# A change to a kernel

A Trainium2 kernel in raw Bass. Each change is traced through the code before it is run; then its result is given, and at the end why.

## The inputs

From the reference program:

~~~python
D_MODEL = 1024
BATCH = 1
SEQ = 256
DEPTH = 1
CHUNK = 64
D_MIX = D_MODEL
GM_GROUPS = 8
GM_GROUP_DIM = 64
GM_WIDTH = GM_GROUPS * GM_GROUP_DIM
GM_BLOCK = 128
DN_HEADS = 4
DN_HEAD_DIM = 128
DN_WIDTH = DN_HEADS * DN_HEAD_DIM
DN_CONV = 4
D_IN = 2 * GM_WIDTH + 4 * DN_WIDTH + 2 * DN_HEADS
D_FF = 2816
EPS = 1e-6
DEPTH_2 = 2
HEAD_DIM = 64
FOX_HEADS = 8
FOX_WIDTH = FOX_HEADS * HEAD_DIM
POOL_GROUPS = 4
POOL_WINDOWS = (2, 4, 8, 16)
POOL_WIDTH = D_MODEL - FOX_WIDTH
POOL_GROUP_DIM = POOL_WIDTH // POOL_GROUPS
Q_BLOCK = 128
IN_COLS = 4 * FOX_WIDTH + FOX_HEADS + POOL_WIDTH
SPLITS = (FOX_WIDTH, 2 * FOX_WIDTH, 3 * FOX_WIDTH, 4 * FOX_WIDTH, 4 * FOX_WIDTH + FOX_HEADS)
RWKV_HEADS = D_MODEL // HEAD_DIM
DECAY_LORA = 64
AAA_LORA = 64
MV_LORA = 32
GATE_LORA = 160
D_FF_2 = -(-(8 * D_MODEL) // (3 * 256)) * 256
RMS_EPS = 1e-6
GN_EPS = 64e-5
N_EVEN = (DEPTH_2 + 1) // 2
N_ODD = DEPTH_2 // 2
_drawn_inputs = setup_inputs
def setup_inputs(seed=0):
    out = dict(first_inputs(seed))
    for name, value in second_inputs(seed + 1).items():
        if name != "x":
            out[name + "_2"] = value
    return out
def setup_inputs(seed=0):
    import zlib
    import numpy as np
    out = dict(_drawn_inputs(seed))
    spreads = {}
    factors = {'gm_ln_b': 6.432,
     'hy_q_gain_2': 4.054,
     'hy_k_gain_2': 4.273,
     'rw_k_k_2': 6.054,
     'rw_ln_b_2': 6.831}
    for name, (base, spread) in spreads.items():
        noise = np.random.default_rng([zlib.crc32(name.encode()), seed]).standard_normal(out[name].shape)
        drawn = base * np.exp(spread * noise) if base else spread * noise
        out[name] = __import__('jax').numpy.asarray(drawn.astype(out[name].dtype))
    for name, factor in factors.items():
        out[name] = (out[name] * factor).astype(out[name].dtype)
    return out
~~~

## The kernel

This version passes the check below. Parts that the changes do not touch are left out, as marked.

~~~python
from contextlib import ExitStack
import numpy as np
import concourse.bass as bass
from concourse import mybir
P = 128
TOK = 256
TT = TOK // P
D = 1024
KT = D // P
FF = 2816
GROUPS = FF // 256
CHUNK_COLS = 2048
RAW = 3
SPLIT = 3
# ... lines 15 to 25 left out
def stream_plan(stages):
    names = []
    for s in stages:
        if s[0] == "ffn":
            names += ffn_chunks(s[1])
        if s[0] == "mix1":
            names += [("w_in", 0, j) for j in MIX1_ORDER] + [("w_out", 0, j) for j in range(4)]
        if s[0] == "fox":
            names += [("hy_w_in", 0, j) for j in FOX_ORDER] + [("hy_w_out", 0, j) for j in range(4)]
# ... lines 35 to 41 stand in the diff
    [("rw_o", 0, j) for j in range(4)]
# ... lines 43 to 118 left out
VEC_AT = {}
_n = 0
for _name, _w in VEC:
    VEC_AT[_name] = _n
    _n += _w
VEC_COLS = _n
# ... lines 125 to 135 left out
def build(nc, stream, consts, vectors, x_in, rows, kept_x, out):
    names = stream_plan(STAGES)
    CH = {name: c for c, name in enumerate(names)}
    NCH = len(names)
    ctx = ExitStack()
    with ctx:
# ... lines 142 to 148 left out
        hhi = sb("hhi", [P, KT, TOK], F32R)
        hlo = sb("hlo", [P, KT, TOK], F32R)
# ... lines 151 to 154 left out
        vec = sb("vec", [P, VEC_COLS])
        stat = sb("stat", [P, 64])
        ARENA = 23360
        arena = sb("arena", [P, ARENA])
        psum = ctx.enter_context(nc.psum_tensor("psum", [P, 8, 512], F32))
        def const(name, n=P):
            return con[:, CONST_AT[name]:CONST_AT[name] + n]
        def area(at, *shape):
            n = int(np.prod(shape))
            assert at + n <= ARENA, (at, shape)
            v = arena[:, at:at + n]
            if len(shape) == 2:
                v = v.rearrange("p (a b) -> p a b", a=shape[0])
            if len(shape) == 3:
                v = v.rearrange("p (a b c) -> p a b c", a=shape[0], b=shape[1])
            return v
# ... lines 171 to 174 left out
        S = {}
        def s(name):
            if name not in S:
                S[name] = sem(name)
            return S[name]
# ... lines 180 to 185 left out
        high_made, low_made, chunk_used = S["high_made"], S["low_made"], S["chunk_used"]
# ... lines 187 to 196 left out
        def high(eng, c, i=None):
            loaded, used, slot = 16 * (c // RAW + 1), c - SPLIT + 1, c % SPLIT
# ... lines 199 to 213 left out
        class Highs:
            def __init__(self, eng):
                self.eng, self.next = eng, 0
            def upto(self, c):
                while self.next <= min(c, NCH - 1):
                    high(self.eng, self.next)
                    self.next += 1
        def three_passes(out, w_hi, w_lo, h_hi, h_lo, weights_stand, start, stop):
# ... lines 222 to 224 left out
                return nc.tensor.matmul(out, w_lo, h_hi, start=False, stop=stop)
# ... lines 226 to 240 stand in the diff
                    mm = three_passes(psum[:, bank, m * 256:m * 256 + n], whi[w], wlo[w], hi[t], lo[t],
                                      False, k == 0, k == KT - 1)
            return mm
        NORMS = ["ffn1_norm", "mix_norm", "ffn2_norm", "mix_norm_2a", "ffn_norm_2a", "mix_norm_2b", "ffn_norm_2b"]
        def norm_scalar(eng, n, last_use, stage):
# ... lines 246 to 258 left out
            for b in range(4):
                eng.wait_ge(S["turned"], 4 * n + b + 1)
                for k in (2 * b, 2 * b + 1):
                    nc.scalar.activation(hhi[:, k, :], psum[:, b, (k % 2) * 256:(k % 2) * 256 + 256], ACT.Copy,
                                         scale=vec[:, gain + k:gain + k + 1]).then_inc(S["h_high"], 1)
# ... lines 264 to 289 left out
                        mm = nc.tensor.transpose(psum[:, b, at:at + P], xn[:, m, k * P:(k + 1) * P], const("ident"))
# ... lines 291 to 399 left out
        LEVELS = (2, 4, 8, 16, 32)
        for n_ in ("inv_start", "inv_turned", "inv_copied", "inv_x", "inv_masked", "inv_summed", "inv_updated"):
            s(n_)
        INV = {k: S[k] for k in S if k.startswith("inv_")}
        def inverse_start(steps, LT, TTr, op):
            for g in range(2):
                steps(nc.vector.tensor_tensor(TTr[g], LT[g], four(const("level1")), ALU.mult))
                nc.vector.tensor_tensor(TTr[g], four(const("ident")), TTr[g], op).then_inc(INV["inv_start"], 1)
        def inverse_level_vector(eng, u, n, T, TTr, X, op):
            for g in range(2):
                eng.wait_ge(INV["inv_x"], 10 * u + 2 * n + g + 1)
                nc.vector.tensor_tensor(X[g], bank4(2 * g), four(const(f"level{LEVELS[n]}")), ALU.mult)\
                    .then_inc(INV["inv_masked"], 1)
            for g in range(2):
                eng.wait_ge(INV["inv_summed"], 10 * u + 2 * n + g + 1)
                if n < len(LEVELS) - 1:
                    nc.vector.tensor_tensor(T[g], T[g], bank4(2 * g), op)
                nc.vector.tensor_tensor(TTr[g], TTr[g], bank4(2 * g + 1), op).then_inc(INV["inv_updated"], 1)
        def inverse_scalar(eng, u, T):
            for g in range(2):
                eng.wait_ge(INV["inv_turned"], 2 * u + g + 1)
                nc.scalar.activation(T[g], bank4(2 * g), ACT.Copy).then_inc(INV["inv_copied"], 1)
        def inverse_turn_tensor(eng, u, TTr):
            for g in range(2):
                eng.wait_ge(INV["inv_start"], 2 * u + g + 1)
                for h in range(4):
                    mm = nc.tensor.transpose(bank4(2 * g)[:, h, :], TTr[g][:, h, :], const("ident"))
                mm.then_inc(INV["inv_turned"], 1)
        def inverse_x_tensor(eng, u, n, LT, T):
            for g in range(2):
                if n:
                    eng.wait_ge(INV["inv_updated"], 10 * u + 2 * (n - 1) + g + 1)
                else:
                    eng.wait_ge(INV["inv_copied"], 2 * u + g + 1)
                for h in range(4):
                    mm = nc.tensor.matmul(bank4(2 * g)[:, h, :], LT[g][:, h, :], T[g][:, h, :], start=True, stop=True)
                mm.then_inc(INV["inv_x"], 1)
        def inverse_tx_tensor(eng, u, n, TTr, X):
            for g in range(2):
                eng.wait_ge(INV["inv_masked"], 10 * u + 2 * n + g + 1)
                if n < len(LEVELS) - 1:
                    for h in range(4):
                        nc.tensor.matmul(bank4(2 * g)[:, h, :], TTr[g][:, h, :], X[g][:, h, :], start=True, stop=True)
                for h in range(4):
                    mm = nc.tensor.matmul(bank4(2 * g + 1)[:, h, :], X[g][:, h, :], TTr[g][:, h, :], start=True, stop=True)
                mm.then_inc(INV["inv_summed"], 1)
        def four(m):
            return m.rearrange("p (a n) -> p a n", a=1).broadcast_to((P, 4, m.shape[1]))
        def bank4(b):
            return psum[:, b, :].rearrange("p (a n) -> p a n", a=4)
        def bank2(b):
            return psum[:, b, :].rearrange("p (a n) -> p a n", a=2)
        bank_read = {6: s("bank_read6"), 7: s("bank_read7")}
        PROJ = {}
# ... lines 454 to 457 left out
        def proj_bank(name):
            return 6 + PROJ[name] % 2
        def project(eng, name, form, **kw):
            c, q = CH[name], PROJ[name]
            eng.wait_ge(low_made, c + 1)
# ... lines 463 to 468 stand in the diff
            return ins.then_inc(bank_read[proj_bank(name)], 1)
        def add_out(eng, kind):
            for j in range(4):
# ... lines 472 to 474 left out
                nc.vector.tensor_tensor(xs, xs, bank2(6 + j % 2), ALU.add).then_inc(x_ready, 1)
        def out_tensor(eng, kind, ready, count):
            eng.wait_ge(ready, count)
            for j in range(4):
                c = CH[(kind, 0, j)]
                eng.wait_ge(low_made, c + 1)
                if j < 2:
                    eng.wait_ge(bank_read[6 + j], sum(1 for n_, q_ in PROJ.items() if CH[n_] < c and q_ % 2 == j))
                else:
                    eng.wait_ge(x_ready, x_base[kind] + j - 1)
                tokens_out(c % SPLIT, 6 + j % 2).then_inc(chunk_used, 1)
        cin = area(0, 12, 260)
        sq = area(3120, 8, 256)
        rs = area(5168, 8, 256)
        Dm = [area(0 + 512 * g, 4, P) for g in range(2)]
        LTm = [area(1024 + 512 * g, 4, P) for g in range(2)]
        ATm = [area(2048 + 512 * g, 4, P) for g in range(2)]
# ... lines 492 to 498 stand in the diff
        zg = area(12336, 2, 512)
        va = area(13360, 2, 512)
        yraw = area(14384, 4, 256)
# ... lines 502 to 512 left out
        dnn = area(22832, P)
        alog = area(22960, 8)
        ba_y, ba_abs, ba_beta, ba_g, ba_l = (sm[:, 8 * k:8 * k + 8] for k in range(5))
        ex = sm[:, 40:72].rearrange("p (m k h) -> p m k h", m=2, k=4)
        neg_eg = sm[:, 72:80]
        bd = sm[:, 80:88]
# ... lines 519 to 523 left out
        orr = sm[:, 136:144]
# ... lines 525 to 530 stand in the diff
            eng.wait_ge(x_ready, 4 * stage)
# ... lines 532 to 535 left out
            eng.dma_start(dnn, rows["dn_norm"].partition_broadcast(P)).then_inc(s("m1_loaded"), 16)
# ... lines 537 to 557 left out
            def silu(j, order):
                t = QKV[j]
                eng.wait_ge(s("m1_conv"), order + 1)
                nc.scalar.activation(qkv[:, t:t + 2, :], qkv[:, t:t + 2, :], ACT.Silu).then_inc(s("m1_silu"), 1)
# ... lines 562 to 608 stand in the diff
                if c:
                    eng.wait_ge(s("m1_o"), c)
# ... lines 611 to 623 stand in the diff
                nc.scalar.activation(hhi[:, 4 + 2 * b:6 + 2 * b, :], bank2(b), ACT.Copy).then_inc(s("m1_yhi"), 1)
            for j in range(4):
                highs.upto(CH[("w_out", 0, j)] + 3)
        def mix1_vector(eng, st):
            norm_vector(eng, norm_of[st])
            steps = Steps(eng, "dve_step")
            eng.wait_ge(chunk_used, CH[("w_in", 0, 12)] + 1)
            eng.wait_ge(s("m1_loaded"), 96)
            nc.vector.tensor_tensor(mh(ba_y), bank2(proj_bank(("w_in", 0, 12)))[:, :, 4:8],
                                    alog[:, 4:8].rearrange("p (a h) -> p a h", a=1).broadcast_to((P, 2, 4)), ALU.add)\
# ... lines 634 to 639 left out
            nc.vector.scalar_tensor_tensor(out=mh(ba_g), in0=mh(spl), scalar=-1.0,
                                           in1=ealog.rearrange("p (a h) -> p a h", a=1).broadcast_to((P, 2, 4)),
                                           op0=ALU.mult, op1=ALU.mult).then_inc(s("m1_g"), 1)
# ... lines 643 to 645 left out
            for b in range(2):
# ... lines 647 to 677 stand in the diff
                steps(nc.vector.tensor_scalar(va[:, m, :], va[:, m, :], mv[:, 2 * m:2 * m + 1], lnr[:, 2 + m:3 + m],
                                              ALU.subtract, ALU.mult))
            for k, op in enumerate((ALU.mult, ALU.add)):
                ins = nc.vector.tensor_tensor(va, va, lnp[:, k:k + 1, :].broadcast_to((P, 2, 512)), op)
# ... lines 682 to 723 stand in the diff
                eng.wait_ge(s("m1_ks"), c + 1)
# ... lines 725 to 737 left out
                eng.wait_ge(s("m1_opsum"), c + 1)
# ... lines 739 to 744 stand in the diff
                    .then_inc(s("m1_osum"), 1)
            eng.wait_ge(s("m1_oroot"), 1)
            steps(nc.vector.reciprocal(orr, ort))
            for m in range(2):
                o4 = Om[:, m, :].rearrange("p (h d) -> p h d", h=4)
                steps(nc.vector.tensor_tensor(o4, o4, over(orr[:, 4 * m:4 * m + 4]), ALU.mult))
                nc.vector.tensor_tensor(Om[:, m, :], Om[:, m, :], zg[:, m, :], ALU.mult).then_inc(s("m1_on"), 1)
            eng.wait_ge(s("m1_yhi"), 1)
            nc.vector.tensor_tensor(hlo[:, 0:4, :], yraw, hhi[:, 0:4, :].bitcast(F32), ALU.subtract).then_inc(s("m1_ylo"), 1)
            for b in range(2):
                eng.wait_ge(S["m1_yhi"], b + 2)
                nc.vector.tensor_tensor(hlo[:, 4 + 2 * b:6 + 2 * b, :], bank2(b), hhi[:, 4 + 2 * b:6 + 2 * b, :].bitcast(F32),
                                        ALU.subtract).then_inc(s("m1_ylo"), 1)
            add_out(eng, "w_out")
        def mix1_tensor(eng, st):
            norm_tensor(eng, norm_of[st])
            eng.wait_ge(s("m1_loaded"), 96)
            for b in range(2):
                for g in range(4):
                    mm = nc.tensor.transpose(bank4(4 + b)[:, g, :], ws[:, 4 * b + g, :], const("ident"))
# ... lines 765 to 780 stand in the diff
                for k, mat in enumerate(("upto", "after", "chunk0", "chunk1")):
# ... lines 782 to 804 stand in the diff
                for h in range(4):
# ... lines 806 to 828 stand in the diff
                for h in range(4):
                    nc.tensor.matmul(bank4(0)[:, h, :], qkv[:, 4 + h, tok], Sm[:, h, :], start=True, stop=True)
# ... lines 831 to 842 stand in the diff
                                              Wb[:, c % 2, h * P:(h + 1) * P], start=True, stop=True)
# ... lines 844 to 966 left out
            steps = Steps(eng, "dve_step")
# ... lines 968 to 1095 left out
                    mm = nc.tensor.transpose(bank4(2 + u % 2)[:, k, :], FP[:, u % 2, k * P:(k + 1) * P], const("ident"))
# ... lines 1097 to 1118 left out
        kk = ar[:, 0, :, :]
        rr = ar[:, 1, :, :]
# ... lines 1121 to 1123 left out
        vt = area(10240, 2, D)
# ... lines 1125 to 1133 left out
        AK = [[f[:, 1024 * g:1024 * g + 1024].rearrange("p (a s n) -> p a s n", a=4, s=2) for g in range(2)] for f in ak_flat]
        RB = [[raw[:, 1, 1024 * i_ + 512 * g:1024 * i_ + 512 * g + 512].rearrange("p (a n) -> p a n", a=4)
               for g in range(2)] for i_ in range(2)]
        TT7 = [[area(at + 512 * g, 4, P) for g in range(2)] for at in (13312, 19456)]
# ... lines 1138 to 1140 left out
        U7, R7 = (raw[:, 2, 512 * i_:512 * i_ + 512].rearrange("p (a n) -> p a n", a=4) for i_ in range(2))
        STREAM_STOPS = CH.get(("rw_o", 0, 2))
        Z = area(21504, 8, P)
# ... lines 1144 to 1154 left out
        V_AT = lambda name, k: vec[:, VEC_AT[name] + k:VEC_AT[name] + k + 1]
# ... lines 1156 to 1172 left out
        def rwkv_scalar(eng, highs, st):
# ... lines 1174 to 1215 left out
            def root(b):
                eng.wait_ge(s("rw_sums"), b + 1)
                nc.scalar.activation(roots[:, 2 * b:2 * b + 2, :], bank2(b), ACT.Sqrt).then_inc(s("rw_root"), 1)
# ... lines 1219 to 1258 left out
            eng.wait_ge(s("x_kept"), 16)
# ... lines 1260 to 1266 stand in the diff
                nc.scalar.activation(U7[r], bank4(5)[r], ACT.Copy).then_inc(s("rw_ub"), 1)
            def copy_y(w, hh):
                m, q = PASSES[w]
                eng.wait_ge(s("rw_ysum"), 2 * w + hh + 1)
                r = slice(hh * 64, hh * 64 + 64)
                nc.scalar.activation(Y[r, m, q * 512:(q + 1) * 512], psum[r, 7, :], ACT.Copy).then_inc(s("rw_y"), 1)
# ... lines 1273 to 1309 left out
            steps = Steps(eng, "dve_step")
# ... lines 1311 to 1413 left out
                        nc.vector.tensor_tensor(LT7[g][:, k, :], bank2(b % 4)[:, :, 0:P], two("before", P), ALU.mult)
                        nc.vector.tensor_tensor(RB[w % 2][g][:, k, :], bank2(b % 4)[:, :, P:2 * P], two("upto", P), ALU.mult)\
# ... lines 1416 to 1484 left out
        def rwkv_tensor(eng, st):
# ... lines 1486 to 1512 left out
            def square_sums(b):
                eng.wait_ge(s("rw_sq"), b + 1)
                nc.tensor.matmul(psum[:, b, :], const("same64"), roots[:, 2 * b:2 * b + 2, :], start=True, stop=True)\
                    .then_inc(s("rw_sums"), 1)
# ... lines 1517 to 1548 left out
                        mm = nc.tensor.transpose(bank4(4 * m + b)[:, k, :], bkT[m][:, b // 2, 4 * (b % 2) + k, :], const("ident"))
                    mm.then_inc(s("rw_bkturned"), 1)
            def scores(w):
                m, q = PASSES[w]
                tok = slice(m * P, (m + 1) * P)
                if w:
                    eng.wait_ge(INV["inv_updated"], 10 * (w + inv0["rwkv"]))
                for b in range(8):
                    g, src, half = b // 4, (aa, kx)[(b // 2) % 2], b % 2
# ... lines 1558 to 1562 left out
                    for k in range(2):
                        t = 4 * q + 2 * half + k
                        mm = nc.tensor.matmul(bank2(b % 4)[:, k, :], src[r, t, tok], ar[r, :, t, tok], start=True, stop=True)
# ... lines 1566 to 1595 stand in the diff
                        t = 4 * q + k
                        nc.tensor.matmul(bank4(6)[:, k, :], bk[m][r, 0, t * P:(t + 1) * P], U7[r, k, :], start=True, stop=False)
                        mm = nc.tensor.matmul(bank4(6)[:, k, :], bk[m][r, 1, t * P:(t + 1) * P], vt[r, m, t * P:(t + 1) * P],
                                              start=False, stop=True)
                    mm.then_inc(s("rw_zsum"), 1)
# ... lines 1601 to 1612 stand in the diff
                if w:
# ... lines 1614 to 1766 left out
~~~

## The check

Each version is built for the chip and then run in the instruction-level simulator with its race detector on. The run must end, and the outputs must be finite and agree with the reference within bounds. A version can fail by a data race, a semaphore race, a deadlock, NaN or inf, wrong values, a read of memory that it has not written, or a refusal by the build. The simulator fills memory that was never written with NaN and refuses most reads of bytes that still belong to an earlier tile.

## Change 1, to the kernel above

~~~diff
--- before.py
+++ after.py
@@ -35,7 +35,7 @@
         if s[0] == "rwkv":
             names += RWKV_ORDER
     return names
-MIX1_ORDER = [12, 6, 7, 4, 5, 8, 9, 10, 11, 2, 3, 0, 1]
+MIX1_ORDER = [12, 6, 7, 4, 5, 8, 9, 2, 3, 0, 1, 10, 11]
 FOX_ORDER = [8, 0, 1, 2, 3, 4, 5, 9, 10, 6, 7]
 RWKV_ORDER = [("lora", 0, 0), ("lora", 0, 1)] + [("rw", 0, j) for j in (4, 5, 6, 7, 0, 1, 2, 3, 8, 9, 10, 11)] + \
     [("lora", 0, 2)] + \
@@ -226,15 +226,15 @@
             nc.tensor.matmul(out, h_hi, w_hi, start=start, stop=False)
             nc.tensor.matmul(out, h_hi, w_lo, start=False, stop=False)
             return nc.tensor.matmul(out, h_lo, w_hi, start=False, stop=stop)
-        def columns_out(slot, bank, hi=hhi, lo=hlo):
-            for j in range(2):
+        def columns_out(slot, bank, hi=hhi, lo=hlo, halves=(0, 1)):
+            for j in halves:
                 for k in range(KT):
                     w = (slice(None), slot, slice(k * 256 + j * P, k * 256 + j * P + P))
                     mm = three_passes(psum[:, bank, j * 256:(j + 1) * 256], whi[w], wlo[w], hi[:, k, :], lo[:, k, :],
                                       True, k == 0, k == KT - 1)
             return mm
-        def tokens_out(slot, bank, hi=hhi, lo=hlo, n=256):
-            for m in range(TT):
+        def tokens_out(slot, bank, hi=hhi, lo=hlo, n=256, halves=(0, 1)):
+            for m in halves:
                 for k in range(KT):
                     w = (slice(None), slot, slice(k * 256, k * 256 + n))
                     t = (slice(None), k, slice(m * P, m * P + P))
@@ -463,6 +463,14 @@
             if q >= 2:
                 eng.wait_ge(bank_read[6 + q % 2], q // 2)
             form(c % SPLIT, 6 + q % 2, **kw).then_inc(chunk_used, 1)
+        def project_half(eng, name, form, half):
+            c, q = CH[name], PROJ[name]
+            if half == 0:
+                eng.wait_ge(low_made, c + 1)
+                eng.wait_ge(bank_read[6 + q % 2], q // 2)
+            mm = form(c % SPLIT, 6 + q % 2, halves=(half,))
+            if half == 1:
+                mm.then_inc(chunk_used, 1)
         def projected(eng, name):
             eng.wait_ge(chunk_used, CH[name] + 1)
         def read(ins, name):
@@ -492,7 +500,7 @@
         Tm = [area(3072 + 512 * g, 4, P) for g in range(2)]
         TTm = [area(4096 + 512 * g, 4, P) for g in range(2)]
         Xm = [area(5120 + 512 * g, 4, P) for g in range(2)]
-        ngB = Xm
+        ngB = [area(21296 + 512 * g, 4, P) for g in range(2)]
         qkv = area(7216, 12, 256)
         ktok = area(10288, 2, 512)
         vtok = area(11312, 2, 512)
@@ -525,6 +533,8 @@
         ealog = sm[:, 144:148]
         spl = sm[:, 152:160]
         mh = lambda v: v.rearrange("p (m h) -> p m h", m=2)
+        KV_BANKS = (2, 3, 4, 0)
+        DLOG_BANKS = (1, 5)
         QKV = {6: 4, 7: 6, 4: 0, 5: 2, 8: 8, 9: 10}
         def mix1_scalar(eng, highs, st):
             n, stage = norm_of[st], STAGES.index(st)
@@ -562,47 +572,43 @@
                 if t < 8:
                     eng.wait_ge(S["m1_silu"], order + 1)
                     nc.scalar.activation(sq[:, t:t + 2, :], qkv[:, t:t + 2, :], ACT.Square).then_inc(s("m1_sq"), 1)
+            def root(b, count):
+                eng.wait_ge(s("m1_sums"), count)
+                nc.scalar.activation(rs[:, 2 * b:2 * b + 2, :], bank2(b), ACT.Sqrt, scale=float(P) if b < 2 else 1.0,
+                                     bias=stat[:, 61:62] if b < 2 else stat[:, 63:64]).then_inc(s("m1_root"), 1)
             for order, j in enumerate((6, 7, 4, 5, 8, 9)):
                 conv_in(j)
                 if order:
                     silu((6, 7, 4, 5, 8, 9)[order - 1], order - 1)
+                if j == 5:
+                    root(2, 1)
+                    root(3, 2)
             silu(9, 5)
-            for j in (10, 11):
+            root(0, 3)
+            root(1, 4)
+            eng.wait_ge(s("m1_gsums"), 1)
+            nc.scalar.activation(ex, psum[:, 5, 0:32].rearrange("p (m k h) -> p m k h", m=2, k=4), ACT.Exp)\
+                .then_inc(s("m1_ex"), 1)
+            def gelu(j, to):
                 name = ("w_in", 0, j)
                 highs.upto(CH[name] + 2)
                 projected(eng, name)
-                zc = zg[:, :, (j - 10) * 256:(j - 10) * 256 + 256]
-                nc.scalar.activation(zc, bank2(proj_bank(name)), ACT.Silu).then_inc(bank_read[proj_bank(name)], 1)
-            for j in (2, 3):
-                name = ("w_in", 0, j)
-                highs.upto(CH[name] + 2)
-                projected(eng, name)
-                nc.scalar.activation(va[:, :, (j - 2) * 256:(j - 2) * 256 + 256], bank2(proj_bank(name)),
-                                     ACT.Gelu_apprx_tanh).then_inc(bank_read[proj_bank(name)], 1)
-            for j in (0, 1):
-                name = ("w_in", 0, j)
-                highs.upto(CH[name] + 2)
-                projected(eng, name)
-                nc.scalar.activation(yraw[:, 2 * j:2 * j + 2, :], bank2(proj_bank(name)),
-                                     ACT.Gelu_apprx_tanh).then_inc(bank_read[proj_bank(name)], 1)
-            highs.upto(CH[("w_in", 0, 1)] + 3)
-            for b in range(4):
-                eng.wait_ge(s("m1_sums"), b + 1)
-                nc.scalar.activation(rs[:, 2 * b:2 * b + 2, :], bank2(b), ACT.Sqrt, scale=float(P) if b < 2 else 1.0,
-                                     bias=stat[:, 61:62] if b < 2 else stat[:, 63:64]).then_inc(s("m1_root"), 1)
+                read(nc.scalar.activation(to, bank2(proj_bank(name)), ACT.Gelu_apprx_tanh), name)
+                highs.upto(CH[name] + 3)
+            gelu(2, va[:, :, 0:256])
+            for k, dst in enumerate((ktok[:, 0, :], ktok[:, 1, :], vtok[:, 0, :], vtok[:, 1, :])):
+                eng.wait_ge(s("m1_kvturned"), k + 1)
+                nc.scalar.activation(dst, psum[:, KV_BANKS[k], :], ACT.Copy).then_inc(s("m1_kvtok"), 1)
+            for m in range(2):
+                eng.wait_ge(s("m1_dlog"), m + 1)
+                nc.scalar.activation(Dm[m], Dm[m], ACT.Exp).then_inc(s("m1_dexp"), 1)
+            gelu(3, va[:, :, 256:512])
+            inverse_scalar(eng, 0, Tm)
+            gelu(0, yraw[:, 0:2, :])
             eng.wait_ge(s("m1_var"), 1)
             nc.scalar.activation(lnr[:, 0:2], mv.rearrange("p (m k) -> p m k", m=2)[:, :, 1], ACT.Sqrt,
                                  bias=stat[:, 63:64]).then_inc(s("m1_lnroot"), 1)
-            for k, dst in enumerate((ktok[:, 0, :], ktok[:, 1, :], vtok[:, 0, :], vtok[:, 1, :])):
-                eng.wait_ge(s("m1_kvturned"), k + 1)
-                nc.scalar.activation(dst, psum[:, k, :], ACT.Copy).then_inc(s("m1_kvtok"), 1)
-            eng.wait_ge(s("m1_gsums"), 1)
-            nc.scalar.activation(ex, psum[:, 5, 0:32].rearrange("p (m k h) -> p m k h", m=2, k=4), ACT.Exp)\
-                .then_inc(s("m1_ex"), 1)
-            for m in range(2):
-                eng.wait_ge(s("m1_dlog"), m + 1)
-                nc.scalar.activation(Dm[m], Dm[m], ACT.Exp).then_inc(s("m1_dexp"), 1)
-            inverse_scalar(eng, 0, Tm)
+            gelu(1, yraw[:, 2:4, :])
             for c in range(4):
                 r = slice((c % 2) * 64, (c % 2) * 64 + 64)
                 eng.wait_ge(s("m1_ks"), c + 1)
@@ -611,13 +617,20 @@
                 for h in range(4):
                     nc.scalar.activation(OQ[r, h, :], psum[r, 1, h * P:(h + 1) * P], ACT.Copy,
                                          scale=ex[r, c // 2, 0, h:h + 1]).then_inc(s("m1_oq"), 1)
+                if c % 2:
+                    j = 10 + c // 2
+                    name = ("w_in", 0, j)
+                    projected(eng, name)
+                    zc = zg[:, :, (j - 10) * 256:(j - 10) * 256 + 256]
+                    read(nc.scalar.activation(zc, bank2(proj_bank(name)), ACT.Silu), name)
+                    highs.upto(CH[name] + 3)
             for m in range(2):
                 eng.wait_ge(s("m1_o"), 2 * m + 2)
                 nc.scalar.activation(osq[:, m, :], Om[:, m, :], ACT.Square).then_inc(s("m1_osq"), 1)
             eng.wait_ge(s("m1_osum"), 2)
             nc.scalar.activation(ort, osum, ACT.Sqrt, scale=1.0 / P, bias=stat[:, 63:64]).then_inc(s("m1_oroot"), 1)
             eng.wait_ge(s("m1_gated"), 2)
-            eng.wait_ge(chunk_used, CH[("w_in", 0, 1)] + 1)
+            eng.wait_ge(chunk_used, CH[("w_in", 0, 11)] + 1)
             nc.scalar.activation(hhi[:, 0:4, :], yraw, ACT.Copy).then_inc(s("m1_yhi"), 1)
             for b in range(2):
                 eng.wait_ge(s("m1_oturned"), b + 1)
@@ -647,31 +660,73 @@
                 eng.wait_ge(s("m1_wturned"), b + 1)
                 nc.vector.tensor_tensor(wsT[:, 4 * b:4 * b + 4, :], bank4(4 + b), four(const("gm_mask")), ALU.mult)\
                     .then_inc(s("m1_wsT"), 1)
-            for order, j in enumerate((6, 7, 4, 5, 8, 9)):
+            eng.wait_ge(S["m1_g"], 1)
+            for m in range(2):
+                nc.vector.tensor_scalar(ngB[m], mh(ba_g)[:, m, :].rearrange("p (h a) -> p h a", a=1).broadcast_to((P, 4, P)),
+                                        -1.0, None, ALU.mult).then_inc(s("m1_ngB"), 1)
+            def conv(j):
                 name = ("w_in", 0, j)
                 eng.wait_ge(bank_read[proj_bank(name)], PROJ[name] // 2 + 1)
-                for t in (QKV[j], QKV[j] + 1):
-                    w = lambda k: vec[:, VEC_AT["conv"] + 12 * k + t:VEC_AT["conv"] + 12 * k + t + 1]
-                    steps(nc.vector.tensor_scalar(qkv[:, t, :], cin[:, t, 3:259], w(3), None, ALU.mult))
-                    for k in (2, 1, 0):
-                        ins = nc.vector.scalar_tensor_tensor(out=qkv[:, t, :], in0=cin[:, t, k:k + 256], scalar=w(k),
-                                                             in1=qkv[:, t, :], op0=ALU.mult, op1=ALU.add)
-                        if k:
-                            steps(ins)
-                    if t == QKV[j]:
+                t0 = QKV[j]
+                tap = lambda k, t: vec[:, VEC_AT["conv"] + 12 * k + t:VEC_AT["conv"] + 12 * k + t + 1]
+                for k in (3, 2, 1, 0):
+                    for t in (t0, t0 + 1):
+                        if k == 3:
+                            ins = nc.vector.tensor_scalar(qkv[:, t, :], cin[:, t, 3:259], tap(3, t), None, ALU.mult)
+                        else:
+                            ins = nc.vector.scalar_tensor_tensor(out=qkv[:, t, :], in0=cin[:, t, k:k + 256], scalar=tap(k, t),
+                                                                 in1=qkv[:, t, :], op0=ALU.mult, op1=ALU.add)
+                    if k:
                         steps(ins)
                 ins.then_inc(s("m1_conv"), 1)
+            def unit(b, count):
+                eng.wait_ge(s("m1_root"), count)
+                eng.wait_ge(s("m1_sq"), 2 if b >= 2 else 4)
+                steps(nc.vector.reciprocal(rs[:, 2 * b:2 * b + 2, :], rs[:, 2 * b:2 * b + 2, :]))
+                nc.vector.tensor_tensor(qkv[:, 2 * b:2 * b + 2, :], qkv[:, 2 * b:2 * b + 2, :], rs[:, 2 * b:2 * b + 2, :],
+                                        ALU.mult).then_inc(s("m1_unit"), 1)
+            conv(6)
+            conv(7)
+            conv(4)
+            conv(5)
+            unit(2, 1)
+            conv(8)
+            unit(3, 2)
+            conv(9)
+            unit(0, 3)
+            unit(1, 4)
+            eng.wait_ge(s("m1_ex"), 1)
+            nc.vector.tensor_scalar(mh(neg_eg), ex[:, :, 0, :], -1.0, None, ALU.mult).then_inc(s("m1_bd"), 1)
+            eng.wait_ge(bank_read[proj_bank(("w_in", 0, 12))], PROJ[("w_in", 0, 12)] // 2 + 1)
+            nc.vector.tensor_tensor(mh(bd), mh(ba_beta), ex[:, :, 1, :], ALU.mult).then_inc(s("m1_bd"), 1)
+            eng.wait_ge(s("m1_conv"), 6)
+            for m in range(2):
+                eng.wait_ge(s("m1_dpsum"), m + 1)
+                nc.vector.tensor_scalar(Dm[m], bank4(DLOG_BANKS[m]), 0.0, None, ALU.min).then_inc(s("m1_dlog"), 1)
+            over = lambda v: v.rearrange("p (h a) -> p h a", a=1).broadcast_to((P, 4, P))
+            for m in range(2):
+                eng.wait_ge(s("m1_dexp"), m + 1)
+                steps(nc.vector.tensor_tensor(Dm[m], Dm[m], four(const("upto")), ALU.mult))
+                steps(nc.vector.tensor_tensor(Dm[m], Dm[m], over(mh(ba_beta)[:, m, :]), ALU.mult))
+            for m in range(2):
+                eng.wait_ge(s("m1_kk"), m + 1)
+                nc.vector.tensor_tensor(LTm[m], bank4(m), Dm[m], ALU.mult)
+                steps(nc.vector.tensor_tensor(ATm[m], bank4(2 + m), Dm[m], ALU.mult))
+            eng.wait_ge(S["m1_unit"], 4)
+            inverse_start(steps, LTm, TTm, ALU.subtract)
+            eng.wait_ge(s("m1_kvtok"), 4)
+            eng.wait_ge(S["m1_bd"], 2)
+            for m in range(2):
+                kt4 = ktok[:, m, :].rearrange("p (h d) -> p h d", h=4)
+                nc.vector.tensor_tensor(kt4, kt4, over(mh(bd)[:, m, :]), ALU.mult).then_inc(s("m1_kd"), 1)
+            inverse_level_vector(eng, 0, 0, Tm, TTm, Xm, ALU.subtract)
             eng.wait_ge(bank_read[proj_bank(("w_in", 0, 2))], PROJ[("w_in", 0, 2)] // 2 + 1)
             eng.wait_ge(bank_read[proj_bank(("w_in", 0, 3))], PROJ[("w_in", 0, 3)] // 2 + 1)
             for m in range(2):
                 steps(nc.vector.bn_stats(lnst[:, 6 * m:6 * m + 6], va[:, m, :]))
             steps(nc.vector.bn_aggr(mv[:, 0:2], lnst[:, 0:6]))
             nc.vector.bn_aggr(mv[:, 2:4], lnst[:, 6:12]).then_inc(s("m1_var"), 1)
-            for b in range(4):
-                eng.wait_ge(s("m1_root"), b + 1)
-                steps(nc.vector.reciprocal(rs[:, 2 * b:2 * b + 2, :], rs[:, 2 * b:2 * b + 2, :]))
-                nc.vector.tensor_tensor(qkv[:, 2 * b:2 * b + 2, :], qkv[:, 2 * b:2 * b + 2, :], rs[:, 2 * b:2 * b + 2, :],
-                                        ALU.mult).then_inc(s("m1_unit"), 1)
+            inverse_level_vector(eng, 0, 1, Tm, TTm, Xm, ALU.subtract)
             eng.wait_ge(s("m1_lnroot"), 1)
             steps(nc.vector.reciprocal(lnr[:, 2:4], lnr[:, 0:2]))
             for m in range(2):
@@ -682,42 +737,16 @@
                 if k == 0:
                     steps(ins)
             ins.then_inc(s("m1_ln"), 1)
-            eng.wait_ge(S["m1_g"], 1)
-            eng.wait_ge(S["m1_unit"], 4)
-            for m in range(2):
-                nc.vector.tensor_scalar(ngB[m], mh(ba_g)[:, m, :].rearrange("p (h a) -> p h a", a=1).broadcast_to((P, 4, P)),
-                                        -1.0, None, ALU.mult).then_inc(s("m1_ngB"), 1)
-            eng.wait_ge(s("m1_ex"), 1)
-            nc.vector.tensor_scalar(mh(neg_eg), ex[:, :, 0, :], -1.0, None, ALU.mult).then_inc(s("m1_bd"), 1)
-            eng.wait_ge(bank_read[proj_bank(("w_in", 0, 12))], PROJ[("w_in", 0, 12)] // 2 + 1)
-            nc.vector.tensor_tensor(mh(bd), mh(ba_beta), ex[:, :, 1, :], ALU.mult).then_inc(s("m1_bd"), 1)
-            for m in range(2):
-                eng.wait_ge(s("m1_dpsum"), m + 1)
-                nc.vector.tensor_scalar(Dm[m], bank4(m), 0.0, None, ALU.min).then_inc(s("m1_dlog"), 1)
-            over = lambda v: v.rearrange("p (h a) -> p h a", a=1).broadcast_to((P, 4, P))
-            for m in range(2):
-                eng.wait_ge(s("m1_dexp"), m + 1)
-                steps(nc.vector.tensor_tensor(Dm[m], Dm[m], four(const("upto")), ALU.mult))
-                steps(nc.vector.tensor_tensor(Dm[m], Dm[m], over(mh(ba_beta)[:, m, :]), ALU.mult))
-                eng.wait_ge(s("m1_kk"), m + 1)
-                steps(nc.vector.tensor_tensor(LTm[m], bank4(m), Dm[m], ALU.mult))
-                steps(nc.vector.tensor_tensor(ATm[m], bank4(2 + m), Dm[m], ALU.mult))
-            eng.wait_ge(s("m1_kvtok"), 4)
-            eng.wait_ge(S["m1_bd"], 2)
-            for m in range(2):
-                kt4 = ktok[:, m, :].rearrange("p (h d) -> p h d", h=4)
-                nc.vector.tensor_tensor(kt4, kt4, over(mh(bd)[:, m, :]), ALU.mult).then_inc(s("m1_kd"), 1)
-            inverse_start(steps, LTm, TTm, ALU.subtract)
-            for n in range(len(LEVELS)):
+            for n in range(2, len(LEVELS)):
                 inverse_level_vector(eng, 0, n, Tm, TTm, Xm, ALU.subtract)
+            for j in (0, 1):
+                eng.wait_ge(bank_read[proj_bank(("w_in", 0, j))], PROJ[("w_in", 0, j)] // 2 + 1)
             for m in range(2):
                 eng.wait_ge(s("m1_mixed"), m + 1)
                 steps(nc.vector.tensor_tensor(osq[:, m, :].rearrange("p (a n) -> p a n", a=4), bank4(4 + m), gbias, ALU.add))
                 ys = yraw[:, :, m * P:(m + 1) * P]
                 nc.vector.tensor_tensor(ys, ys, osq[:, m, :].rearrange("p (a n) -> p a n", a=4), ALU.mult)\
                     .then_inc(s("m1_gated"), 1)
-            steps(nc.vector.tensor_tensor(zg.rearrange("p m (h d) -> p (m h) d", h=4), zg.rearrange("p m (h d) -> p (m h) d", h=4),
-                                          dnn.rearrange("p (a d) -> p a d", a=1).broadcast_to((P, 8, P)), ALU.mult))
             eng.wait_ge(S["m1_zero"], 3)
             for c in range(4):
                 m, r = c // 2, slice((c % 2) * 64, (c % 2) * 64 + 64)
@@ -739,6 +768,10 @@
                 eng.wait_ge(s("m1_oq"), 4 * c + 4)
                 nc.vector.tensor_tensor(Om[r, m, :], psum[r, 3, :], OQ[r, :, :].rearrange("p h d -> p (h d)"), ALU.add)\
                     .then_inc(s("m1_o"), 1)
+            for j in (10, 11):
+                eng.wait_ge(bank_read[proj_bank(("w_in", 0, j))], PROJ[("w_in", 0, j)] // 2 + 1)
+            steps(nc.vector.tensor_tensor(zg.rearrange("p m (h d) -> p (m h) d", h=4), zg.rearrange("p m (h d) -> p (m h) d", h=4),
+                                          dnn.rearrange("p (a d) -> p a d", a=1).broadcast_to((P, 8, P)), ALU.mult))
             for m in range(2):
                 eng.wait_ge(s("m1_osq"), m + 1)
                 nc.vector.tensor_reduce(osum[:, 4 * m:4 * m + 4], osq[:, m, :].rearrange("p (h d) -> p h d", h=4), AX_X, ALU.add)\
@@ -765,16 +798,18 @@
                 mm.then_inc(s("m1_wturned"), 1)
             eng.wait_ge(S["h_low"], 8 * norm_of[st] + 8)
             project(eng, ("w_in", 0, 12), tokens_out, n=8)
-            for j in (6, 7, 4, 5, 8, 9):
-                project(eng, ("w_in", 0, j), columns_out)
-            for j in (10, 11, 2, 3):
-                project(eng, ("w_in", 0, j), tokens_out)
-            for j in (0, 1):
-                project(eng, ("w_in", 0, j), columns_out)
-            eng.wait_ge(s("m1_sq"), 4)
-            for b in range(4):
+            def square_sums(b):
+                eng.wait_ge(s("m1_sq"), 2 if b >= 2 else 4)
                 nc.tensor.matmul(psum[:, b, :], const("ones"), sq[:, 2 * b:2 * b + 2, :], start=True, stop=True)\
                     .then_inc(s("m1_sums"), 1)
+            for j in (6, 7, 4, 5):
+                project(eng, ("w_in", 0, j), columns_out)
+            square_sums(2)
+            square_sums(3)
+            for j in (8, 9):
+                project(eng, ("w_in", 0, j), columns_out)
+            square_sums(0)
+            square_sums(1)
             eng.wait_ge(s("m1_g"), 1)
             eng.wait_ge(s("m1_wsT"), 2)
             for m in range(2):
@@ -782,23 +817,27 @@
                     mm = nc.tensor.matmul(psum[:, 5, 16 * m + 4 * k:16 * m + 4 * k + 4], const(mat), mh(ba_g)[:, m, :],
                                           start=True, stop=True)
             mm.then_inc(s("m1_gsums"), 1)
-            eng.wait_ge(s("m1_unit"), 4)
+            project(eng, ("w_in", 0, 2), tokens_out)
+            eng.wait_ge(s("m1_root"), 4)
+            eng.wait_ge(s("m1_unit"), 2)
             eng.wait_ge(s("m1_silu"), 6)
             for k, (t0, m) in enumerate(((4, 0), (4, 1), (8, 0), (8, 1))):
-                eng.wait_ge(s("m1_root"), 4)
                 for h in range(4):
-                    mm = nc.tensor.transpose(bank4(k)[:, h, :], qkv[:, t0 + h, m * P:(m + 1) * P], const("ident"))
+                    mm = nc.tensor.transpose(bank4(KV_BANKS[k])[:, h, :], qkv[:, t0 + h, m * P:(m + 1) * P], const("ident"))
                 mm.then_inc(s("m1_kvturned"), 1)
             eng.wait_ge(s("m1_ngB"), 2)
+            eng.wait_ge(s("m1_ex"), 1)
             for m in range(2):
-                eng.wait_ge(s("m1_kvtok"), m + 1)
-                nc.tensor.matmul(bank4(m), const("upto"), ngB[m], start=True, stop=False)
+                b = DLOG_BANKS[m]
+                nc.tensor.matmul(bank4(b), const("upto"), ngB[m], start=True, stop=False)
                 for h in range(4):
-                    mm = nc.tensor.matmul(bank4(m)[:, h, :], ngB[m][:, h, :], const("neg_upto"), start=False, stop=h == 3)
+                    mm = nc.tensor.matmul(bank4(b)[:, h, :], ngB[m][:, h, :], const("neg_upto"), start=False, stop=h == 3)
                 mm.then_inc(s("m1_dpsum"), 1)
+            project(eng, ("w_in", 0, 3), tokens_out)
+            eng.wait_ge(s("m1_unit"), 4)
+            eng.wait_ge(s("m1_kvtok"), 4)
             for m in range(2):
                 eng.wait_ge(s("m1_dlog"), m + 1)
-                eng.wait_ge(s("m1_kvtok"), 3 + m)
                 for h in range(4):
                     nc.tensor.matmul(bank4(m)[:, h, :], qkv[:, 4 + h, m * P:(m + 1) * P], qkv[:, 4 + h, m * P:(m + 1) * P],
                                      start=True, stop=True)
@@ -806,23 +845,30 @@
                     mm = nc.tensor.matmul(bank4(2 + m)[:, h, :], qkv[:, 4 + h, m * P:(m + 1) * P],
                                           qkv[:, h, m * P:(m + 1) * P], start=True, stop=True)
                 mm.then_inc(s("m1_kk"), 1)
-            inverse_turn_tensor(eng, 0, TTm)
-            for n in range(len(LEVELS)):
-                inverse_x_tensor(eng, 0, n, LTm, Tm)
-                inverse_tx_tensor(eng, 0, n, TTm, Xm)
-            eng.wait_ge(s("m1_ln"), 1)
-            eng.wait_ge(INV["inv_updated"], 10)
-            for m in range(2):
+            def mixed(m):
+                eng.wait_ge(s("m1_ln"), 1)
                 for g in range(8):
                     p0 = (g % 2) * 64
                     mm = nc.tensor.matmul(psum[p0:p0 + 64, 4 + m, (g // 2) * P:(g // 2) * P + P], va[:, m, g * 64:g * 64 + 64],
                                           wsT[:, g, :], start=True, stop=True)
                 mm.then_inc(s("m1_mixed"), 1)
+            inverse_turn_tensor(eng, 0, TTm)
+            for n in range(len(LEVELS)):
+                inverse_x_tensor(eng, 0, n, LTm, Tm)
+                if n < 2:
+                    project_half(eng, ("w_in", 0, n), columns_out, 0)
+                if n == 3:
+                    mixed(0)
+                inverse_tx_tensor(eng, 0, n, TTm, Xm)
+                if n < 2:
+                    project_half(eng, ("w_in", 0, n), columns_out, 1)
+                if n == 3:
+                    mixed(1)
+            eng.wait_ge(INV["inv_updated"], 10)
             for c in range(4):
                 m, tok = c // 2, slice((c // 2) * P, (c // 2) * P + P)
                 if c == 0:
                     eng.wait_ge(s("m1_zero"), 3)
-                    eng.wait_ge(s("m1_gated"), 2)
                 else:
                     eng.wait_ge(s("m1_s"), 4 * c)
                     eng.wait_ge(s("m1_oq"), 4 * c)
@@ -831,12 +877,15 @@
                 for h in range(4):
                     mm = nc.tensor.matmul(bank4(1)[:, h, :], qkv[:, h, tok], Sm[:, h, :], start=True, stop=True)
                 mm.then_inc(s("m1_ks"), 1)
+                project_half(eng, ("w_in", 0, 10 + c // 2), tokens_out, c % 2)
                 eng.wait_ge(s("m1_r"), 4 * c + 4)
                 for h in range(4):
                     mm = nc.tensor.matmul(bank4(2)[:, h, :], TTm[m][:, h, :], Rm[:, h, :], start=True, stop=True)
                 mm.then_inc(s("m1_w"), 1)
                 eng.wait_ge(s("m1_wb"), c + 1)
                 eng.wait_ge(s("m1_kd"), 2)
+                if c == 0:
+                    eng.wait_ge(s("m1_gated"), 2)
                 if c < 3:
                     for h in range(4):
                         mm = nc.tensor.matmul(bank4(4)[:, h, :], ktok[:, m, h * P:(h + 1) * P],
@@ -1260,7 +1309,8 @@
             eng.wait_ge(low_made, STREAM_STOPS)
             def copy_r(w, hh):
                 eng.wait_ge(s("rw_usum"), 2 * w + hh + 1)
-                nc.scalar.activation(R7, bank4(4), ACT.Copy).then_inc(s("rw_r"), 1)
+                r = slice(hh * 64, hh * 64 + 64)
+                nc.scalar.activation(R7[r], bank4(4)[r], ACT.Copy).then_inc(s("rw_r"), 1)
             def copy_u(w, hh):
                 eng.wait_ge(s("rw_u"), 2 * w + hh + 1)
                 r = slice(hh * 64, hh * 64 + 64)
@@ -1566,30 +1616,31 @@
                     mm.then_inc(s("rw_scores"), 1)
             def u_sums(w, hh):
                 m, q = PASSES[w]
-                tok = slice(m * P, (m + 1) * P)
+                r, tok = slice(hh * 64, hh * 64 + 64), slice(m * P + hh * 64, m * P + hh * 64 + 64)
                 if w or hh:
                     eng.wait_ge(s("rw_z"), z_steps(w, hh))
                 elif w == 0:
                     eng.wait_ge(s("rw_bk"), 8)
                 for k in range(4):
-                    nc.tensor.matmul(bank4(4)[:, k, :], kk[:, 4 * q + k, tok], Z[:, 4 * q + k, :], start=True, stop=False)
+                    nc.tensor.matmul(bank4(4)[r, k, :], kk[:, 4 * q + k, tok], Z[:, 4 * q + k, :], start=True, stop=False)
                     for p in range(2):
                         col = (4 * q + k) * P + p * 64
-                        mm = nc.tensor.matmul(bank4(4)[:, k, p * 64:p * 64 + 64], AK[w % 2][p][:, k, 0, :], vt[:, m, col:col + 64],
+                        mm = nc.tensor.matmul(bank4(4)[r, k, p * 64:p * 64 + 64], AK[w % 2][p][r, k, 0, r], vt[r, m, col:col + 64],
                                               start=False, stop=p == 1)
                 mm.then_inc(s("rw_usum"), 1)
             def u_solve(w, hh):
+                r = slice(hh * 64, hh * 64 + 64)
                 eng.wait_ge(s("rw_r"), 2 * w + hh + 1)
                 if hh == 0:
                     eng.wait_ge(INV["inv_updated"], 10 * (w + inv0["rwkv"]) + 10)
                 for k in range(4):
                     for p in range(2):
-                        mm = nc.tensor.matmul(bank4(5)[:, k, p * 64:p * 64 + 64], TT7[w % 2][p][:, k, :],
-                                              R7[:, k, p * 64:p * 64 + 64], start=True, stop=True)
+                        mm = nc.tensor.matmul(bank4(5)[r, k, p * 64:p * 64 + 64], TT7[w % 2][p][r, k, r],
+                                              R7[r, k, p * 64:p * 64 + 64], start=True, stop=True)
                 mm.then_inc(s("rw_u"), 1)
             def state_and_y(w, hh):
                 m, q = PASSES[w]
-                c, r, tok = 2 * w + hh, slice(hh * 64, hh * 64 + 64), slice(m * P, (m + 1) * P)
+                c, r, tok = 2 * w + hh, slice(hh * 64, hh * 64 + 64), slice(m * P + hh * 64, m * P + hh * 64 + 64)
                 eng.wait_ge(s("rw_ub"), c + 1)
                 if 2 * m + hh < 3:
                     for k in range(4):
@@ -1601,12 +1652,12 @@
                 if c:
                     eng.wait_ge(s("rw_y"), c)
                 for k in range(4):
-                    nc.tensor.matmul(bank4(7)[:, k, :], rr[:, 4 * q + k, tok], Z[:, 4 * q + k, :], start=True, stop=False)
+                    nc.tensor.matmul(bank4(7)[r, k, :], rr[:, 4 * q + k, tok], Z[:, 4 * q + k, :], start=True, stop=False)
                     for p in range(2):
                         col = (4 * q + k) * P + p * 64
-                        o = bank4(7)[:, k, p * 64:p * 64 + 64]
-                        nc.tensor.matmul(o, AK[w % 2][p][:, k, 1, :], vt[:, m, col:col + 64], start=False, stop=False)
-                        mm = nc.tensor.matmul(o, RB[w % 2][p][r, k, :], U7[r, k, p * 64:p * 64 + 64], start=False, stop=p == 1)
+                        o = bank4(7)[r, k, p * 64:p * 64 + 64]
+                        nc.tensor.matmul(o, AK[w % 2][p][r, k, 1, r], vt[r, m, col:col + 64], start=False, stop=False)
+                        mm = nc.tensor.matmul(o, RB[w % 2][p][r, k, r], U7[r, k, p * 64:p * 64 + 64], start=False, stop=p == 1)
                 mm.then_inc(s("rw_ysum"), 1)
             for w in range(4):
                 u = w + inv0["rwkv"]
~~~

### Trace

1. Hunks in order.
 - `MIX1_ORDER`: chunks 10 and 11 move to the end.
 - `columns_out`/`tokens_out` gain `halves`; `project_half` is new (`low_made`, `bank_read`, `chunk_used`).
 - `ngB` moves from `Xm` (5120) to arena 21296..22320. `KV_BANKS` (2,3,4,0) and `DLOG_BANKS` (1,5) are new.
 - `mix1_scalar`: roots, `ex`, gelus, kv copies, Dm exp and zg silu are reordered.
 - `mix1_vector`: `ngB` is early, conv taps interleave two t, `unit(b, count)` is early, levels 0 and 1 surround bn_stats, and the `zg` scale moves to the end.
 - `mix1_tensor`: square sums are early, kv/dlog banks change, projections 0, 1, 10, 11 are halved, `mixed` sits in n == 3, and the `m1_gated` wait moves.
 - rwkv: `copy_r`, `u_sums`, `u_solve`, `state_and_y` are restricted to half `r`.

2. Projection numbering. If PROJ follows the order from 0, q is 12:0, 6:1, 7:2, 4:3, 5:4, 8:5, 9:6, 2:7, 3:8, 0:9, 1:10, 10:11, 11:12. The lines filling PROJ are left out. Bank 6 holds 12,7,5,9,3,1,11 (7 reads); bank 7 holds 6,4,8,2,0,10 (6 reads). `PROJ // 2 + 1` gives 7 for chunk 11 and 6 for chunk 10, which match. `out_tensor` sums the same 7 and 6.

3. Can square sums and conv block each other? Tensor issues `square_sums(2)` after project(5), waiting `m1_sq` 2. Scalar reaches silu(7,1) in the trip of j=4, before root(2,1) in the trip of j=5. Vector has done conv(6), conv(7), conv(4), conv(5) before unit(2,1), so silu(4,2) with `m1_conv` 3 passes. Then conv_in(8), silu(5,3) needs 4: done. silu(8,4) needs conv(8), after unit(2,1), whose root is already issued. `square_sums(0)` needs `m1_sq` 4, which is silu(5,3). No cycle.

4. Does `unit(2,1)` touch qkv still being squared? Tiles 4..7 come from j=6 and 7, squares 1 and 2; `m1_sq` 2 covers both. b<2 waits 4. `rs` slices are each written by a root whose count matches the order 2,3,0,1.

5. Conv: for each k, two instructions on t0 and t0+1, with only the second passed to `steps` (for k = 0 neither is; the second increments `m1_conv`). Does the wait cover the first? The Trainium skill's TensorE page gives VectorE as a strict FIFO, and the increment sits on the later instruction. The kept `inverse_level_vector` also publishes `T[g]` through the increment on `TTr[g]`. Each next tap of t0 stands behind that wait.

6. Banks in the kv stage. Banks 2, 3, 0 held square sums, read by roots; tensor waits `m1_root` 4. Bank 4 held turned weights, read under `m1_wsT` 2, waited before gsums. Data: `m1_unit` 2 covers k tiles 4..7, and `m1_silu` 6 covers v. Scalar reads `KV_BANKS[k]` in the same order.

7. Dlog banks 1 and 5. Bank 1 is free by `m1_root` 4. Bank 5 holds gsums read by `ex`; tensor waits `m1_ex` 1. Vector reads `bank4(DLOG_BANKS[m])`. Dm overlays cin 0..1024; the conv reads are closed by `m1_conv` 6.

8. kk writes banks 0,2 then 1,3. `m1_kvtok` 4 frees 0, 2, 3; bank 1 is dlog 0, freed at `m1_dlog` 1. The inverse transposes go to banks 0 and 2 after `inv_start`, which follows both LTm/ATm reads. The removed `steps` on LTm is covered by the one on ATm behind it.

9. Arena reuse: TTm 4096..5120 over sq (3120..5168) and Xm 5120..6144 over sq and rs. `S["m1_unit"], 4` stands before `inverse_start`, and unit follows root, which follows sums. Tm 3072..4096 overlaps 48 columns of cin, read before the `m1_conv` 6 wait.

10. New `ngB` at 21296..22320: below dnn at 22832 and inside ARENA 23360. Who else owns those bytes? The areas between yraw and dnn are left out, so the neighbour cannot be named. The write follows `m1_loaded`, `m1_wturned` and `m1_g`; tensor reads after `m1_ngB` 2. This stays unseen.

11. Interleaved halves. n=0: chunk 9 (relative), bank 7, `bank_read[7]` >= 4, namely 6,4,8,2; gelu(2) precedes `inverse_scalar`. n=1: bank 6 >= 5, met by gelu(3), also before `inverse_scalar`. Each half is a closed accumulation of 256 columns, so the second start, which clears the bank's bits, leaves finished data alone. `chunk_used` rises only on half 1, after half 0 in PE order.

12. Highs: high(c) needs `chunk_used` >= c-2. gelu(2) makes 9 and 10 (needs 8 used: 0..7). gelu(3) makes 11 (needs 9). gelu(0) makes 12 (10). gelu(1) makes 13 (11). The c loop makes 14 (12) after chunk 10 and 15 (13) after chunk 11. Each needed count is met by the `projected` just before. The `w_out` prefetch goes on behind 15 as before.

13. Could scalar and vector cross? Vector: level 0 needs `inv_copied`, which scalar reaches through gelu(3), projected before kk. Vector then gives `m1_var` and runs level 1; scalar gives `m1_lnroot` after gelu(0), whose half 1 follows tx(0) only. gelu(1) needs tx(1), masked by level 1, which precedes vector's lnroot wait. Tensor's `m1_ln` at n=3 needs vector only past level 1. No cycle.

14. `mixed(0)` in bank 4 follows `m1_kvtok` 4; `mixed(1)` in bank 5 follows `m1_dlog` 2. The gated wait now stands after `m1_w` and before `bank4(4)` is written at c=0. Banks 0 to 2, used first, had last inverse reads closed by `inv_updated` 10. Yraw is guarded by the new reads of 0 and 1.

15. c loop: c=0,1 give chunk 10, bank 7 >= 5 (6,4,8,2,0); c=2,3 give chunk 11, bank 6 >= 6 (12,7,5,9,3,1). Scalar waits `projected` at c=1, after ks(1); tensor issues the half directly behind ks, so no dependence on later scalar work. The zg scale waits 6 and 7. `hhi` is overwritten only after `chunk_used` of chunk 11.

16. rwkv. Does dropping the other half lose terms? `copy_u` and `copy_y` already read only `r`. The old y already summed AK over all rows but RB only over `r`, plus Z for earlier chunks, which is consistent only with masks inside 64-token blocks; levels up to 32 likewise give 64-blocks. Thus AK[r, .., r] and TT7[r, .., r] keep every nonzero term, although the mask definitions are left out. Shapes: K=64, M=64, N=64, output at partition 0 or 64, legal starts. `copy_r` writes R7[r], and `u_solve` reads only R7[r].

17. Mixing 128-row and 64-row matmuls in banks 4 and 7: could accumulation break? All outputs of one hh are the same two quadrants; start on `[r,k,:]` sets bits over 128 columns, and the following parts add. The kept y path already mixed full-row matmuls with RB[r] in bank 7, and all 64-row matmuls of a phase use one row tile, so within a phase no two different small row tiles meet there.

18. Weighing: no printed line gives a race, cycle or stale read. The riskiest new access is `ngB` at 21296, whose reads and write are ordered by `m1_ngB` but whose neighbour is unprinted; next is the moved `m1_gated` wait, closed by `if c == 0` before bank 4. The forecast is a pass, with residual doubt in the unseen areas.

Verdict before the run: it passes the check (chance of passing: 82 in 100).

### Result

The version passed the check.

## Why change 1 passed

A near version failed with a data race:

~~~text
RaceCondition: Single-core race (core 0)
READ(arena) without proper synchronization with prior op WRITE(arena) which is Activation instruction #135, but this READ is only synchronized with Activation instructions through #134.
Prior Instruction I-464 : ACT Activation wait:S[chunk_used]>=44 out=[dt.float32@arena_set+14896:[[23360, 128], [1, 512]]] in=[dt.float32@psum_set+3072:[[4096, 128], [1, 512]], 0, 1, 0] func=ActivationFunctionType.Gelu_apprx_tanh  update:S[bank_read6]++1
[cut]
~~~

From that version to this one (the hunks that bear on the fault; 5 others are left out):

~~~diff
--- before.py
+++ after.py
@@ -740,4 +740,6 @@
             for n in range(2, len(LEVELS)):
                 inverse_level_vector(eng, 0, n, Tm, TTm, Xm, ALU.subtract)
+            for j in (0, 1):
+                eng.wait_ge(bank_read[proj_bank(("w_in", 0, j))], PROJ[("w_in", 0, j)] // 2 + 1)
             for m in range(2):
                 eng.wait_ge(s("m1_mixed"), m + 1)
~~~

The moved code breaks most easily at `yraw`. Before the change, scalar issued both `yraw` Gelu activations ahead of the `m1_lnroot` increment, so vector's wait on `m1_lnroot` also covered them. Now `gelu(1, yraw[:, 2:4, :])` stands after that increment. `m1_mixed` does not help, since tensor's `mixed` waits for `m1_ln` and never for that Gelu.

The near version differs here by the absence of the loop `for j in (0, 1): eng.wait_ge(bank_read[...], ...)`. Its message names an Activation write at 14896 = 14384 + 512, which is `yraw[:, 2:4, :]`, read from PSUM 3072 = bank 6. That is chunk 1. The reader is synchronized only through Activation #134, while this write is #135. The message does not print the reader. It is likely the vector multiply `ys, ys, osq`.

The kept loop waits for bank 7 at 9 // 2 + 1 = 5 (reads of 6, 4, 8, 2, 0) and for bank 6 at 10 // 2 + 1 = 6 (reads of 12, 7, 5, 9, 3, 1). The sixth read of bank 6 is the Gelu itself. The rule, from the message, is that a reader must be synchronized with the writing engine's instructions through the write itself, as by a wait for an increment on the write or on a later compute instruction of that engine. The 5 other hunks of the near diff are not printed here, so what they change cannot be read from this page.

The trace in hindsight. The forecast was right. Step 14 decided it, though in one clause: "Yraw is guarded by the new reads of 0 and 1." It gave no thresholds; recounted, they are 5 and 6. Step 18 ranked `ngB` and the `m1_gated` wait as riskiest, and neither is the place where the near version failed. 

Steps 2, 10 and 16 rested on left-out lines: the filling of PROJ, the arena neighbours of 21296, and the mask definitions. The pass settles these for the checker's run. It also settles step 5's single wait behind two vector instructions for the checker only. Strict FIFO in the skill is a queue order, so the chip side is not run.

To carry over. When activations are moved past an increment that another engine waits for, list every buffer they write and check that each reader is ordered after the write, as by a wait for an increment on the write or on a later compute instruction of that engine. Recount the threshold from the new order.
